# A change to a kernel

A Trainium2 kernel in raw Bass. Each change is traced through the code before it is run; then its result is given, and at the end why.

## The inputs

From the reference program:

~~~python
D_MODEL = 1024
BATCH = 1
SEQ = 256
DEPTH = 2
N_HEADS = 8
QK_NOPE_DIM = 128
QK_ROPE_DIM = 64
QK_DIM = QK_NOPE_DIM + QK_ROPE_DIM
V_HEAD_DIM = 128
Q_LORA_RANK = 384
KV_LORA_RANK = 256
ROPE_THETA = 10000.0
Q_BLOCK = 128
POOL_WINDOWS = (2, 4, 8, 16)
N_POOL_GROUPS = 4
POOL_GROUP_DIM = 128
POOL_DIM = N_POOL_GROUPS * POOL_GROUP_DIM
N_BRANCHES = 2
IN_DIM = POOL_DIM + Q_LORA_RANK + KV_LORA_RANK + QK_ROPE_DIM + N_BRANCHES * D_MODEL
SPLIT_POINTS = (POOL_DIM,
                POOL_DIM + Q_LORA_RANK,
                POOL_DIM + Q_LORA_RANK + KV_LORA_RANK,
                POOL_DIM + Q_LORA_RANK + KV_LORA_RANK + QK_ROPE_DIM)
D_FF = 2816
NORM_EPS = 1e-6
kernel_name = "macaron_gated_pool_mla_trunk"
_drawn_inputs = setup_inputs
def setup_inputs(seed: int = 0) -> dict:
    key = jax.random.key(seed)
    ks = jax.random.split(key, 24)
    f32 = jnp.float32
    def w(k, shape, fan_in):
        return jax.random.normal(k, shape, f32) * (fan_in ** -0.5)
    def gain(k, shape):
        return 1.0 + 0.02 * jax.random.normal(k, shape, f32)
    L, D = DEPTH, D_MODEL
    offsets = jax.random.randint(ks[1], (BATCH, 1), 0, 4096, dtype=jnp.int32)
    positions = offsets + jnp.arange(SEQ, dtype=jnp.int32)[None, :]
    return {
        "x": jax.random.normal(ks[0], (BATCH, SEQ, D), f32),
        "positions": positions,
        "norm_ffn1": gain(ks[2], (L, D)),
        "ffn1_up": w(ks[3], (L, D, 2 * D_FF), D),
        "ffn1_down": w(ks[4], (L, D_FF, D), D_FF),
        "norm_mix": gain(ks[5], (L, D)),
        "w_in": w(ks[6], (L, D, IN_DIM), D),
        "b_gate": 0.02 * jax.random.normal(ks[7], (L, N_BRANCHES * D), f32),
        "pool_maps": w(ks[8], (L, N_POOL_GROUPS, POOL_GROUP_DIM, POOL_GROUP_DIM), POOL_GROUP_DIM),
        "pool_scale": 1.0 + 0.1 * jax.random.normal(ks[9], (L, POOL_DIM), f32),
        "w_pool_proj": w(ks[10], (L, POOL_DIM, D), POOL_DIM),
        "q_latent_norm": gain(ks[11], (L, Q_LORA_RANK)),
        "w_uq": w(ks[12], (L, Q_LORA_RANK, N_HEADS * QK_DIM), Q_LORA_RANK),
        "kv_latent_norm": gain(ks[13], (L, KV_LORA_RANK)),
        "w_ukv": w(ks[14], (L, KV_LORA_RANK, N_HEADS * (QK_NOPE_DIM + V_HEAD_DIM)), KV_LORA_RANK),
        "w_attn_proj": w(ks[15], (L, N_HEADS * V_HEAD_DIM, D), N_HEADS * V_HEAD_DIM),
        "w_out": w(ks[16], (L, D, D), D),
        "norm_ffn2": gain(ks[17], (L, D)),
        "ffn2_up": w(ks[18], (L, D, 2 * D_FF), D),
        "ffn2_down": w(ks[19], (L, D_FF, D), D_FF),
        "final_norm": gain(ks[20], (D,)),
    }
def setup_inputs(seed=0):
    import zlib
    import numpy as np
    out = dict(_drawn_inputs(seed))
    spreads = {}
    factors = {'norm_ffn1': 4.667,
     'norm_mix': 4.07,
     'b_gate': 8.0,
     'q_latent_norm': 8.0,
     'kv_latent_norm': 8.0,
     'norm_ffn2': 5.67,
     'final_norm': 2.956}
    for name, (base, spread) in spreads.items():
        noise = np.random.default_rng([zlib.crc32(name.encode()), seed]).standard_normal(out[name].shape)
        drawn = base * np.exp(spread * noise) if base else spread * noise
        out[name] = __import__('jax').numpy.asarray(drawn.astype(out[name].dtype))
    for name, factor in factors.items():
        out[name] = (out[name] * factor).astype(out[name].dtype)
    return out
~~~

## The kernel

This version passes the check below. Parts that the changes do not touch are left out, as marked.

~~~python
import numpy as np
from contextlib import ExitStack
import concourse.bass as bass
from concourse import mybir
F32 = mybir.dt.float32
F32R = mybir.dt.float32r
I32 = mybir.dt.int32
ACT = mybir.ActivationFunctionType
ALU = mybir.AluOpType
AX = mybir.AxisListType
P = 128
S, D, DEPTH = 256, 1024, 2
TB = S // P
KD = D // P
HEADS, NOPE, ROPE, VD = 8, 128, 64, 128
QK = NOPE + ROPE
QR, KVR = 384, 256
# ... lines 18 to 21 left out
FF = 2816
# ... lines 23 to 27 left out
CH = 256
NCH = FF // CH
KCH = CH // P
GROUP = 2048
WARM, KEEP = 5, 3
RING = 3
N512 = 512
# ... lines 35 to 37 left out
QW = 2 * QK
FFN_GROUPS = 3 * NCH
M_Q, M_KV, M_POOL, M_G0, M_G1, M_G2, M_MAPS, M_G3 = 0, 2, 4, 6, 8, 10, 12, 13
M_PAIR = 15
M_PP = M_PAIR + 2 * PAIRS
M_AP = M_PP + 2
M_WO = M_AP + 4
MIX_GROUPS = M_WO + 4
MIX0 = FFN_GROUPS
# ... lines 47 to 52 stand in the diff
PI_LOW = float(np.nextafter(np.float32(np.pi), np.float32(0)))
ROT_STEPS = 4 + TB + 2 * 8 + 6
QN, QRO, KN, VV = range(4)
PART_ORDER = [(p, part) for p in range(2) for part in (QN, KN, VV, QRO)]
PART_ORDER += [(2, QN), (2, KN), (2, VV), (2, QRO), (3, QN), (3, KN), (3, QRO), (3, VV)]
GU_BANK, TR_BANK = 4, 6
NORM_T_BANK = ((6, 7), (0, 2))
MERGE_T_BANK = ((6, 7), (3, 1))
def shape_constants():
# ... lines 62 to 66 left out
    for g, w in enumerate(WINDOWS):
# ... lines 68 to 72 left out
    half = ROPE // 2
# ... lines 74 to 88 left out
class Event:
    def __init__(self, sem, per_layer, first=0):
        self.sem, self.per_layer, self.first = sem, per_layer, first
    def upto(self, layer, n):
        return layer * self.per_layer + (n + self.first)
def trunk(nc, x_in, positions, gains, ffn1_up, ffn1_down, w_in, b_gate, pool_maps, pool_scale,
          w_pool_proj, q_latent_norm, w_uq, kv_latent_norm, w_ukv, w_attn_proj, w_out,
          ffn2_up, ffn2_down, c_ident, c_causal, c_window, c_inv_count, c_rotary, out):
    with ExitStack() as ctx:
# ... lines 98 to 101 left out
        def event(name, per_layer, first=0):
            return Event(sem(name), per_layer, first)
        x = sb("x", [P, TB, D])
        xs = sb("xs", [P, TB, D])
        raw = sb("raw", [P, RING, GROUP])
        w_hi = sb("w_hi", [P, RING, GROUP], F32R)
        w_lo = sb("w_lo", [P, RING, GROUP], F32R)
        xT = sb("xT", [P, 2, KD, S], F32R)
        pair1 = sb("pair1", [P, 2, KD, S], F32R)
        small_T = sb("small_T", [P, 2, 4 * S], F32R)
        latT = sb("latT", [P, 2, 3 + 3, S], F32R)
        oT = sb("oT", [P, 2, HEADS, S], F32R)
# ... lines 114 to 116 left out
        scores = sb("scores", [P, 2, 3 * S])
# ... lines 118 to 123 left out
        rot = sb("rot", [P, 2 * S])
        pscale = sb("pscale", [P, DEPTH, PG])
        stat = sb("stat", [P, 32])
        psum = ctx.enter_context(nc.psum_tensor("psum", [P, 8, N512], F32))
        silu_sb = scores[:, 0, 0:TB * CH].rearrange("p (t n) -> p t n", t=TB)
# ... lines 129 to 134 stand in the diff
        kvlat_s = xs[:, 1, 0:TB * 3 * P].rearrange("p (t n) -> p t n", t=TB)
        rot_a = xs[:, 1, 3 * S:3 * S + TB * ROPE].rearrange("p (t n) -> p t n", t=TB)
        rot_b = xs[:, 1, 3 * S + TB * ROPE:3 * S + 2 * TB * ROPE].rearrange("p (t n) -> p t n", t=TB)
        qlT, kvT, krT = latT[:, :, 0:3, :], latT[:, :, 3:5, :], latT[:, :, 5, :]
        rot_f = rot[:, 0:S]
        rot_t = rot[:, S:2 * S].rearrange("p (t c n) -> p t c n", t=TB, c=2)
        def pair(p, part):
            if (p, part) == (2, VV):
                return oT[:, :, HEADS - 2:HEADS, :]
            buf = (xT, pair1)[p % 2]
# ... lines 145 to 164 left out
        loads_begun = sem("loads_begun")
        raw_landed = [sem(f"raw_landed{i}") for i in range(RING)]
# ... lines 167 to 178 left out
        w_hi_done = event("w_hi_done", GROUPS)
        w_lo_done = event("w_lo_done", GROUPS, RING)
        w_used = event("w_used", GROUPS, RING)
# ... lines 182 to 191 left out
        norm_lo = event("norm_lo", 3 * QUARTERS, QUARTERS)
        sq_done = event("sq_done", 3 * TB)
        ms_done = event("ms_done", 3 * TB)
        rstd_done = event("rstd_done", 3 * TB)
        gu_done = event("gu_done", 2 * NCH)
# ... lines 197 to 204 stand in the diff
        lat_ms = event("lat_ms", 2)
        lat_rstd, lat_scale = event("lat_rstd", 2), event("lat_scale", 2)
        lat_normed = event("lat_normed", 2)
        krot_step = event("krot_step", 4)
        lat_tr, lat_hi, lat_lo = event("lat_tr", 2 * TB), event("lat_hi", 2 * TB), event("lat_lo", 2 * TB)
# ... lines 210 to 224 left out
        ups, downs = (ffn1_up, ffn2_up), (ffn1_down, ffn2_down)
        def blk(t):
            return slice(t * P, (t + 1) * P)
        def flat(v, i):
            return v[:, i].rearrange("p a n -> p (a n)")
        def products(eng, L, ev, i, t, g):
            if t == 0:
                eng.wait_ge(ev.sem, ev.upto(L, i + 1))
            else:
                eng.wait_ge(w_used.sem, w_used.upto(L, g + 1))
# ... lines 235 to 240 left out
        def half(h):
            return slice(h * N512, (h + 1) * N512)
        def part_count(p, part):
            return PART_ORDER.index((p, part)) + 1
        def y_ready(eng, L, s, h, t):
            n = TB * h + t
            if s != 2:
                g = FFN_GROUPS if s == 1 else GROUPS
                if n == 3:
                    eng.wait_ge(w_used.sem, w_used.upto(L, g))
                else:
                    eng.wait_ge(y_done.sem, y_done.upto(L, (0 if s == 1 else 5) + n + 1))
            elif t == 0:
                eng.wait_ge(y_done.sem, y_done.upto(L, 3 + h + 1))
            else:
                eng.wait_ge(w_used.sem, w_used.upto(L, MIX0 + M_WO + 2 * h + 2))
# ... lines 257 to 263 stand in the diff
            return xs[:, p % 2, half(1)]
        def part_products(eng, L, p, part):
            products(eng, L, part_done, 2 * p + part // 2, part % 2, MIX0 + M_PAIR + 2 * p + part // 2)
        def banks(b):
            return psum[:, b:b + 2, :].rearrange("p b n -> p (b n)")
        def mix_source(m, L):
# ... lines 270 to 277 left out
            for c, m0 in enumerate((M_G0, M_G1, M_G2, M_G3)):
# ... lines 279 to 292 left out
        def split_pieces(m):
# ... lines 294 to 301 left out
            def src(a, b):
# ... lines 303 to 306 left out
            return [(dst(0, NOPE), src(0, NOPE)), (dst(2 * NOPE, ROPE), src(NOPE, QK))]
        block = ctx.enter_context(nc.Block())
        @block.sync
        def _(sp):
            def load(L, q, r, src, dst=None):
                if dst is None:
                    k, n = src.shape[1:]
                    dst = raw[:, r, 0:k * n].rearrange("p (k n) -> p k n", k=k)
                sp.wait_ge(w_lo_done.sem, w_lo_done.upto(L, RING * q + r + 1 - RING))
                sp.sem_inc(loads_begun, 1)
                sp.dma_start(dst, src).then_inc(raw_landed[r], 16)
            def load_up(L, f, q, r, j, a):
                src = ups[f][L, a * 4 * P:(a + 1) * 4 * P, :].rearrange("(k p) (u n) -> p k u n", p=P, u=2)
# ... lines 320 to 325 stand in the diff
                src = ups[0][0, a * 4 * P:(a + 1) * 4 * P, :].rearrange("(k p) (u n) -> p k u n", p=P, u=2)
                dst = raw[:, a, :].rearrange("p (k u n) -> p k u n", k=4, u=2)
                for k in range(4):
                    sp.dma_start(dst[:, k], src[:, k, :, 0:CH]).then_inc(first_landed[a][k], 16)
            def ffn(L, f):
                q0 = f * FFN2_0 // RING
                if L == 0 and f == 0:
                    load_first(0)
                    for t in range(TB):
                        sp.dma_start(x[:, t, half(1)], x_in[0, blk(t), half(1)]).then_inc(x_landed[1][t], 16)
                    load_first(1)
# ... lines 337 to 353 stand in the diff
                ffn(L, 0)
                for m in range(MIX_GROUPS):
                    load(L, (MIX0 + m) // RING, m % RING, mix_source(m, L))
                ffn(L, 1)
            out_v = out.rearrange("b (t p) d -> p (b t) d", p=P)
            for t in range(TB):
                for h in range(2):
                    sp.wait_ge(out_rows[h], t + 1)
                    sp.dma_start(out_v[:, t, half(h)], xs[:, t, half(h)]).then_inc(out_landed, 16)
            sp.wait_ge(out_landed, 16 * TB * 2)
        @block.gpsimd
        def _(pool):
            def broadcast(dst, src, landed):
                return pool.dma_start(dst, src.to_broadcast(list(dst.shape))).then_inc(landed, 16)
# ... lines 368 to 370 left out
            def load_tables():
                pool.wait_ge(act_done.sem, act_done.upto(0, 4 * TB))
# ... lines 373 to 381 left out
            def rsqrt(dst, src, width, done):
                return pool.tensor_tensor(dst, src, half_neg[:, 0:width], ALU.pow).then_inc(done.sem, 1)
# ... lines 384 to 399 left out
            def rotary_angles():
# ... lines 401 to 404 left out
                for t in range(TB):
                    cols = slice(S + t * P, S + (t + 1) * P)
# ... lines 407 to 441 left out
            def rest(L):
# ... lines 443 to 482 left out
        def _(act):
            def split(L, q, r, m=None, twos=0):
                per_layer = GROUPS // RING + 2 * UPS[r]
                act.wait_ge(raw_landed[r], (L * per_layer + q + 1 + twos - (2 if r < 2 else 0)) * 16)
                act.wait_ge(w_used.sem, w_used.upto(L, RING * q + r + 1 - RING))
                for dst, src in split_pieces(m):
                    last = act.activation(dst(w_hi[:, r, :]), src(raw[:, r, :]), ACT.Copy)
                last.then_inc(w_hi_done.sem, 1)
# ... lines 491 to 495 left out
            def first_norm(h, t):
# ... lines 497 to 500 left out
                act.activation(xT[:, 0, 4 * h:4 * h + 4, blk(t)], first_x(h, t), ACT.Copy).then_inc(norm_hi.sem, 1)
# ... lines 502 to 508 left out
            def begin():
                act.sem_inc(w_hi_done.sem, 1)
                act.wait_ge(gain_turned, 1)
                act.activation(gain_T, psum[:, 1, 0:KD], ACT.Copy).then_inc(gain_kept, 1)
# ... lines 513 to 531 left out
            def high(L, after, n, dst, src, done):
                act.wait_ge(after.sem, after.upto(L, n))
                act.activation(dst, src, ACT.Copy).then_inc(done.sem, 1)
# ... lines 535 to 541 left out
            def norm_one(L, s, h, t):
                high(L, norm_tr, quarter(s, h, t), xT[:, 0, 4 * h:4 * h + 4, blk(t)],
                     tr_view(NORM_T_BANK[h][t]), norm_hi)
            def norm(L, s, h):
                for t in range(TB):
                    norm_one(L, s, h, t)
            def rstd(t):
                return stat[:, NRS + t:NRS + t + 1]
            def silu(L, f, j):
# ... lines 551 to 577 stand in the diff
                    split(L + 1, 0, 0, None, 1)
                hidden(L, f, j)
            def operands(L, p, which):
                for part in which:
                    src = psum[:, 2 + part, :]
                    if part == QRO:
                        high(L, rope_done, p + 1, flat(pair(p, part), 0), rope_rows(p), part_hi)
# ... lines 585 to 588 left out
                    act.activation(flat(pair(p, part), 0), src, ACT.Copy).then_inc(part_hi.sem, 1)
# ... lines 590 to 596 left out
            def softmax(L, p):
# ... lines 598 to 600 left out
                for i, (cols, bank) in enumerate(zip(ROWS, (6, 6, 7, 7))):
                    n = cols.stop - cols.start
                    src = psum[:, bank, (i % 2) * n:(i % 2 + 1) * n]
# ... lines 604 to 615 left out
            def latent_squares(L, i):
                done, m, bank, dst, n = ((q_done, M_Q, 4, qlat_s, QR), (kv_done, M_KV, 2, kvlat_s, KVR))[i]
# ... lines 618 to 750 left out
        def _(dve):
            def mul_add(dst, a, c, b):
                return dve.scalar_tensor_tensor(out=dst, in0=a, scalar=c, in1=b, op0=ALU.mult, op1=ALU.add)
            def times(dst, a, b):
                return dve.tensor_tensor(dst, a, b, ALU.mult)
            def minus(dst, a, b):
                return dve.tensor_tensor(dst, a, b, ALU.subtract)
            def split(L, q, r, m=None):
                dve.wait_ge(w_hi_done.sem, w_hi_done.upto(L, RING * q + r + 1))
                for dst, src in split_pieces(m):
                    last = minus(dst(w_lo[:, r, :]), src(raw[:, r, :]), dst(w_hi[:, r, :].bitcast(F32)))
                last.then_inc(w_lo_done.sem, 1)
# ... lines 763 to 767 left out
            def low(L, high_done, n, dst, src, hi, done):
                dve.wait_ge(high_done.sem, high_done.upto(L, n))
                minus(dst, src, hi.bitcast(F32)).then_inc(done.sem, 1)
# ... lines 771 to 787 left out
            def rstd(t):
                return stat[:, NRS + t:NRS + t + 1]
# ... lines 790 to 866 left out
            def last_rows():
                dve.wait_ge(gain_landed, DEPTH * 3 * 16)
                for t in range(TB):
                    for h in range(2):
# ... lines 871 to 873 left out
                        else:
                            dve.wait_ge(w_used.sem, w_used.upto(DEPTH - 1, GROUPS))
                        mul_add(x[:, t, half(h)], psum[:, 2 * t + h, :], 0.5, x[:, t, half(h)]).then_inc(final_x, 1)
# ... lines 877 to 881 left out
                times(xs[:, 1, half(1)], x[:, 1, half(1)], gain[:, half(1)]).then_inc(final_last, 1)
# ... lines 883 to 885 left out
                dve.tensor_scalar(xs[:, 1, half(1)], xs[:, 1, half(1)], rstd(1), None, ALU.mult).then_inc(out_rows[1], 1)
            def final_mean(t):
                part, ms = stat[:, LMS + t:LMS + t + 1], stat[:, NMS + t:NMS + t + 1]
                dve.wait_ge(final_sq, 2 * t + 2)
                dve.tensor_scalar(part, stat[:, LSQ + 2 * t:LSQ + 2 * t + 1], 1.0 / D, EPS,
                                  ALU.mult, ALU.add).then_inc(final_part, 1)
                dve.wait_ge(final_part, t + 1)
                mul_add(ms, stat[:, LSQ + 2 * t + 1:LSQ + 2 * t + 2], 1.0 / D, part).then_inc(final_ms, 1)
            def final_scale(t, h):
                dve.wait_ge(final_rstd, t + 1)
                dve.scalar_tensor_tensor(out=xs[:, t, half(h)], in0=x[:, t, half(h)], scalar=rstd(t),
                                         in1=gain[:, half(h)], op0=ALU.mult, op1=ALU.mult).then_inc(out_rows[h], 1)
            def into_ffn2(L):
# ... lines 899 to 906 left out
                update(L, 2, 1, 1)
                norm_low(L, 2, 1, 0)
                split(L, FFN2_0 // RING, 2)
                norm_low(L, 2, 1, 1)
# ... lines 911 to 943 stand in the diff
                    dve.wait_ge(bias_landed, (L + 1) * 16 * TB)
                    products(dve, L, gate_done, c, t, MIX0 + (M_G0, M_G1, M_G2, M_G3)[c] + 1)
                    mul_add(g, psum[:, t, :], rstd(t), g).then_inc(gate_biased.sem, 1)
            def latent_norm(L, i):
                bank, dst, n, g0 = ((4, qlat_s, QR, 0), (2, kvlat_s, KVR, QR))[i]
                dve.wait_ge(lat_scale.sem, lat_scale.upto(L, i + 1))
                dve.wait_ge(latg_landed, (L + 1) * 32)
                for t in range(TB):
                    c = LRS + 2 * i + t
                    last = dve.scalar_tensor_tensor(out=dst[:, t, 0:n], in0=psum[:, bank + t, 0:n],
                                                    scalar=stat[:, c:c + 1], in1=lat_gain[:, g0:g0 + n],
                                                    op0=ALU.mult, op1=ALU.mult)
                last.then_inc(lat_normed.sem, 1)
            def latent_mean_squares(L, i):
                n = (QR, KVR)[i]
                dve.wait_ge(lat_sq.sem, lat_sq.upto(L, 2 * i + 2))
                dve.tensor_scalar(stat[:, LMS + 2 * i:LMS + 2 * i + 2], stat[:, LSQ + 2 * i:LSQ + 2 * i + 2],
                                  1.0 / n, EPS, ALU.mult, ALU.add).then_inc(lat_ms.sem, 1)
            def rotate_key(L):
# ... lines 963 to 973 left out
                dve.tensor_tensor(k, rot_a, rot_b, ALU.add).then_inc(krot_step.sem, 1)
# ... lines 975 to 984 left out
            def pool_scale_rows(L, i):
                products(dve, L, pool_done, 0, i, MIX0 + M_MAPS)
                src = banks(6)
# ... lines 988 to 992 left out
                else:
                    scale = pscale[:, bass.ds(L, 1), :].rearrange("p l g -> p (l g)")
# ... lines 995 to 1001 left out
            def operands(L, p, which):
                for part in which:
                    src = psum[:, 2 + part, :]
                    if part == QRO:
                        src = rope_rows(p)
                    low(L, part_hi, part_count(p, part), flat(pair(p, part), 1), src, flat(pair(p, part), 0), part_lo)
            def scale(L, p):
# ... lines 1009 to 1015 left out
            def maxima(L, p):
# ... lines 1017 to 1020 left out
                for i, (bank, n) in enumerate(((6, S), (6, S), (7, P), (7, P))):
                    src = psum[:, bank, (i % 2) * n:(i % 2 + 1) * n]
# ... lines 1023 to 1037 left out
            def gate_b(L, n):
                for t in range(TB):
                    cols = slice(n * N512, (n + 1) * N512)
# ... lines 1041 to 1147 left out
        def _(pe):
            def passes(dst, a_hi, a_lo, b_hi, b_lo, first, last):
                nc.tensor.matmul(dst, a_hi, b_hi, start=first, stop=False)
                nc.tensor.matmul(dst, a_hi, b_lo, start=False, stop=False)
                return nc.tensor.matmul(dst, a_lo, b_hi, start=False, stop=last)
            def wait(ev, L, n):
                pe.wait_ge(ev.sem, ev.upto(L, n))
            def weights(L, q, r):
                wait(w_lo_done, L, RING * q + r + 1)
                return w_hi[:, r, :], w_lo[:, r, :]
# ... lines 1158 to 1165 left out
            def turn_norm(L, s, h, t):
                if h:
                    wait(normed_late[t], L, s)
                else:
                    wait(normed, L, normed_count(s, t))
                tiles(psum[:, NORM_T_BANK[h][t], :], xs[:, t, half(h)], 4, norm_tr)
            def turn_merged(L, h, t):
                wait(merged, L, TB * h + t + 1)
                tiles(psum[:, MERGE_T_BANK[h][t], :], xs[:, t, half(h)], 4, mrg_tr)
            def project(w, width, bank, a, stat_T, halves, done=None, before=None, piece=None):
                hi, lo = w
                for t in range(TB):
                    if before is not None:
                        before(t)
                    for k in range(4):
                        if piece is not None and t == 0:
                            piece(k)
                        cols = slice(k * width, (k + 1) * width)
                        last = passes(psum[:, bank[t], 0:width], stat_T[:, 0, 4 * a + k, blk(t)],
                                      stat_T[:, 1, 4 * a + k, blk(t)], hi[:, cols], lo[:, cols],
                                      first=(a == 0 and k == 0), last=(a == halves - 1 and k == 3))
                    if t == 0 and done is not None:
                        last.then_inc(done.sem, 1)
                last.then_inc(w_used.sem, 1)
            def first_product(L, s, w0, w1, width, bank, done, piece=(None, None)):
                def first_half(t):
                    if t == 1:
                        turn_norm(L, s, 1, 0)
                    wait(norm_lo, L, quarter(s, 0, t))
# ... lines 1195 to 1198 left out
                project(w, width, bank, 1, xT, 2, done, before=lambda t: wait(norm_lo, L, quarter(s, 1, t)), piece=piece[1])
            def turn_first(h, t):
                pe.wait_ge(x_landed[h][t], 16)
                tiles(psum[:, NORM_T_BANK[h][t], :], x[:, t, half(h)], 4, norm_tr)
            def whole_products(bank):
                for t in range(TB):
                    if t == 1:
                        turn_first(1, 0)
                    wait(normed, 0, t + 1 - TB)
                    for k in range(4):
                        if t == 0:
                            pe.wait_ge(first_landed[0][k], 16)
                        if k == 2:
                            turn_first(t, 1)
                        last = nc.tensor.matmul(psum[:, bank[t], :], first_x(0, t)[:, k, :],
                                                raw[:, 0, k * N512:(k + 1) * N512], start=(k == 0), stop=False)
# ... lines 1215 to 1231 stand in the diff
                        between(i)
                    for k in range(KCH):
# ... lines 1234 to 1244 stand in the diff
                if f == 0 and L == 0:
                    whole_products(gu)
                    def next_piece(k):
                        if k < 3:
                            pe.wait_ge(first_lo, k + 1)
                        else:
                            wait(w_lo_done, 0, 2)
                    project((w_hi[:, 1, :], w_lo[:, 1, :]), N512, gu, 1, xT, 2, gu_done,
                            before=lambda t: wait(norm_lo, 0, quarter(0, 1, t)), piece=next_piece)
                elif f == 0:
# ... lines 1255 to 1277 stand in the diff
                    down(L, f, q0 + NCH - 1, 2, NCH - 1, turn_next)
                    turn_norm(L, 2 * f + 1, 0, 1)
            def free(L, p, part):
                if p and part == QRO:
                    wait(rope_in, L, p)
                elif p:
                    wait(part_lo, L, part_count(p - 1, part))
            def pair_queries(L, p):
                hi, lo = mix_weights(L, M_PAIR + 2 * p)
                for part, tile0, count in ((QN, 0, 2), (QRO, 2, 1)):
                    free(L, p, part)
                    for i in range(count):
                        for k in range(3):
                            cols = slice(k * QW + (tile0 + i) * P, k * QW + (tile0 + i + 1) * P)
                            last = passes(psum[:, 2 + part, i * S:(i + 1) * S], hi[:, cols], lo[:, cols],
# ... lines 1293 to 1295 left out
                last.then_inc(w_used.sem, 1)
            def pair_keys(L, p):
                hi, lo = mix_weights(L, M_PAIR + 2 * p + 1)
                free(L, p, KN)
                for i in range(2):
                    for k in range(2):
                        cols = slice(k * N512 + i * 2 * P, k * N512 + i * 2 * P + P)
# ... lines 1303 to 1313 left out
                last.then_inc(w_used.sem, 1)
            def pair_scores(L, p):
                wait(part_lo, L, part_count(p, QRO))
                if p:
                    wait(exp_done, L, p)
                else:
                    wait(pool_scaled, L, 2)
                q, qr, k = pair(p, QN), pair(p, QRO), pair(p, KN)
                for t, bank, n in ((1, 6, S), (0, 7, P)):
                    for i in range(2):
                        dst = psum[:, bank, i * n:(i + 1) * n]
                        passes(dst, q[:, 0, i, blk(t)], q[:, 1, i, blk(t)], k[:, 0, i, 0:n], k[:, 1, i, 0:n],
                               first=True, last=False)
                        last = passes(dst, qr[:, 0, i, blk(t)], qr[:, 1, i, blk(t)], krT[:, 0, 0:n], krT[:, 1, 0:n],
                                      first=False, last=True)
# ... lines 1329 to 1352 left out
            def latent(L, i):
                bank, src = ((4, qlat_s), (2, kvlat_s))[i]
# ... lines 1355 to 1370 left out
            def pool_mix(L):
                hi, lo = mix_weights(L, M_MAPS)
# ... lines 1373 to 1486 left out
~~~

## The check

Each version is built for the chip and then run in the instruction-level simulator with its race detector on. The run must end, and the outputs must be finite and agree with the reference within bounds. A version can fail by a data race, a semaphore race, a deadlock, NaN or inf, wrong values, a read of memory that it has not written, or a refusal by the build. The simulator fills memory that was never written with NaN and refuses most reads of bytes that still belong to an earlier tile.

## Change 1, to the kernel above

~~~diff
--- before.py
+++ after.py
@@ -47,6 +47,15 @@
 FFN2_0 = FFN_GROUPS + MIX_GROUPS
 GROUPS = 2 * FFN_GROUPS + MIX_GROUPS
 UPS = (NCH, 1, NCH - 1)
+SEVEN = NCH - 2
+A11, A21, A12, A22, S1, S3, S2, S4 = range(8)
+B11, B12, B21, B22 = range(4)
+T1, T3, T2, T4 = range(4)
+PLAIN, SUMS = 0, 1
+FIRST = ((A11, PLAIN, B11, 4), (A12, PLAIN, B21, 0))
+SECOND = ((S4, PLAIN, B22, 1), (S1, SUMS, T1, 5), (S3, SUMS, T3, 7))
+THIRD = ((S2, SUMS, T2, 6), (A22, SUMS, T4, 2))
+WORK_BANK = 3
 assert GROUPS % RING == 0 and FFN2_0 % RING == 0 and FFN_GROUPS % RING == 0
 ROUND = 1.5 * 2.0 ** 23
 TWO_PI = (6.28125, float(np.float32(0.0019350051879882812)), 3.0199159819344e-07)
@@ -129,6 +138,10 @@
         act_sb = scores[:, 1, 0:TB * CH].rearrange("p (t n) -> p t n", t=TB)
         tmp = scores[:, :, :].rearrange("p a n -> p (a n)")[:, 0:PG * S]
         poolT = oT[:, :, 0:PG, :]
+        tsum = xs[:, :, :].rearrange("p a n -> p (a n)")
+        tsum_hi, tsum_lo = (oT[:, i, :, :].rearrange("p a n -> p (a n)") for i in range(2))
+        m1, u2, u3 = (tsum[:, i * N512:(i + 1) * N512] for i in range(3))
+        hidT, hid_sums = scores[:, :, 2 * S:3 * S], rot[:, :].rearrange("p (a n) -> p a n", a=2)
         mixT = xp[:, :, :].rearrange("p s (g t) -> p s g t", g=PG)
         xpt = xp[:, :, :].rearrange("p s (t n) -> p s t n", t=TB)
         qlat_s = xs[:, 0, 0:TB * QR].rearrange("p (t n) -> p t n", t=TB)
@@ -197,8 +210,16 @@
         silu_done = event("silu_done", 2 * NCH * TB)
         act_done = event("act_done", 2 * NCH * TB)
         hid_tr = event("hid_tr", 2 * NCH)
-        hid_hi = event("hid_hi", 2 * NCH)
-        hid_lo = event("hid_lo", 2 * NCH)
+        hid_hi = event("hid_hi", 2)
+        hid_lo = event("hid_lo", 2)
+        hid_copied = event("hid_copied", 2 * (SEVEN + 1))
+        plainA_hi, plainA_lo = event("plainA_hi", 2 * (SEVEN + 1)), event("plainA_lo", 2 * (SEVEN + 1))
+        sumA_step = event("sumA_step", 2 * 3 * SEVEN)
+        sumA_hi, sumA_lo = event("sumA_hi", 2 * SEVEN), event("sumA_lo", 2 * SEVEN)
+        plainB_hi, plainB_lo = event("plainB_hi", 2 * SEVEN), event("plainB_lo", 2 * SEVEN)
+        sumB_step = event("sumB_step", 2 * 3 * SEVEN)
+        sumB_hi, sumB_lo = event("sumB_hi", 2 * 2 * SEVEN), event("sumB_lo", 2 * 2 * SEVEN)
+        m1_copied, joined = event("m1_copied", 2), event("joined", 2 * 8)
         y_done = event("y_done", 3 + 2 + 3)
         q_done, kv_done, xp_done = event("q_done", 1), event("kv_done", 1), event("xp_done", 1)
         lat_sq = event("lat_sq", 2 * TB)
@@ -257,7 +278,19 @@
         def tr_view(bank):
             return psum[:, bank, :].rearrange("p (k n) -> p k n", k=4)
         def hid_cols(j):
-            return slice(KCH * S, 2 * KCH * S) if isinstance(j, int) and j == NCH - 1 else slice(0, KCH * S)
+            return slice(KCH * S, 2 * KCH * S) if j == NCH - 1 else slice(0, KCH * S)
+        def gu_bank(j, t):
+            if not isinstance(j, int) or 2 <= j < NCH - 1:
+                return WORK_BANK
+            return {0: (4, 5), 1: (WORK_BANK, 7), NCH - 1: (WORK_BANK, 4)}[j][t]
+        def tr_bank(j):
+            return TR_BANK if isinstance(j, int) and j in (0, NCH - 1) else WORK_BANK
+        def quad(v, i):
+            return v[:, i * N512:(i + 1) * N512]
+        def hid_tile(v, i):
+            return v[:, i % 4 // 2, i % 2 * P:(i % 2 + 1) * P]
+        def two(v):
+            return v.rearrange("p (a n) -> p a n", a=2)
         def gu_group(f, j):
             return f * FFN2_0 + (1 if isinstance(j, int) and j == 0 else 3 * j)
         def rope_rows(p):
@@ -320,6 +353,11 @@
                 dst = raw[:, r, :].rearrange("p (k u n) -> p k u n", k=4, u=2)
                 load(L, q, r, src[:, :, 0, bass.ds(j * CH, CH)], dst[:, :, 0, :])
                 sp.dma_start(dst[:, :, 1, :], src[:, :, 1, bass.ds(j * CH, CH)]).then_inc(raw_landed[r], 16)
+            def load_seven(L, f, q, j):
+                sp.wait_ge(sumB_step.sem, sumB_step.upto(L, (f * SEVEN + j - 1) * 3 + 3))
+                sp.sem_inc(loads_begun, 1)
+                sp.dma_start(raw[:, 1, :].rearrange("p (k n) -> p k n", k=KCH),
+                             downs[f][L, bass.ds(j * CH, CH), :].rearrange("(k p) n -> p k n", p=P)).then_inc(raw_landed[1], 16)
             def load_down(L, f, q, r, j):
                 load(L, q, r, downs[f][L, bass.ds(j * CH, CH), :].rearrange("(k p) n -> p k n", p=P))
             def load_first(a):
@@ -337,17 +375,15 @@
                 else:
                     load_up(L, f, q0, 0, 0, 0)
                     load_up(L, f, q0, 1, 0, 1)
-                begun = 1
+                load_up(L, f, q0, 2, 1, 0)
                 if L == 0 and f == 0:
-                    begun = 2
-                    load_up(L, f, q0, 2, 1, 0)
                     sp.wait_ge(whole_done, 1)
-                    load_up(L, f, q0 + 1, 0, 1, 1)
-                    load_down(L, f, q0 + 1, 1, 0)
-                with nc.sync.Fori(begun, NCH) as j:
+                load_up(L, f, q0 + 1, 0, 1, 1)
+                load_down(L, f, q0 + 1, 1, 0)
+                with nc.sync.Fori(2, NCH) as j:
                     load_up(L, f, q0 + j - 1, 2, j, 0)
                     load_up(L, f, q0 + j, 0, j, 1)
-                    load_down(L, f, q0 + j, 1, j - 1)
+                    load_seven(L, f, q0 + j, j - 1)
                 load_down(L, f, q0 + NCH - 1, 2, NCH - 1)
             sp.dma_start(first_gain, gains[0:1, :].rearrange("o (k n) -> (o k) n", k=KD)).then_inc(gain_row_landed, 16)
             for L in range(DEPTH):
@@ -551,27 +587,67 @@
                 if isinstance(j, int) and j == 0:
                     act.wait_ge(rstd_done.sem, rstd_done.upto(L, 2 * TB * f + TB))
                 for t in range(TB):
-                    products(act, L, gu_done, f * NCH + j, t, gu_group(f, j))
-                    act.activation(silu_sb[:, t, :], psum[:, GU_BANK + t, 0:CH], ACT.Silu,
-                                   scale=rstd(t)).then_inc(silu_done.sem, 1)
+                    silu_rows(L, f, j, t)
+            def silu_rows(L, f, j, t):
+                products(act, L, gu_done, f * NCH + j, t, gu_group(f, j))
+                act.activation(silu_sb[:, t, :], psum[:, gu_bank(j, t), 0:CH], ACT.Silu,
+                               scale=rstd(t)).then_inc(silu_done.sem, 1)
             def hidden(L, f, j):
                 high(L, hid_tr, f * NCH + j + 1, small_T[:, 0, hid_cols(j)], psum[:, TR_BANK, :], hid_hi)
+            def copy_hidden(L, f, j):
+                if not (isinstance(j, int) and j == 0):
+                    act.wait_ge(plainA_lo.sem, plainA_lo.upto(L, f * (SEVEN + 1) + j))
+                high(L, hid_tr, f * NCH + j + 1, hidT, two(psum[:, tr_bank(j), :]), hid_copied)
+            def plainA(L, f, d):
+                if not (isinstance(d, int) and d == 0):
+                    act.wait_ge(w_used.sem, w_used.upto(L, RING * (f * FFN2_0 // RING + d) + 2))
+                high(L, hid_copied, f * (SEVEN + 1) + d + 1, two(small_T[:, 0, 0:N512]), hidT, plainA_hi)
+            def sumA(L, f, d):
+                high(L, sumA_step, (f * SEVEN + d) * 3 + 3, two(small_T[:, 0, N512:2 * N512]), hid_sums, sumA_hi)
+            def plainB(L, f, d):
+                q = f * FFN2_0 // RING + d + 1
+                act.wait_ge(raw_landed[1], (L * (GROUPS // RING + 2 * UPS[1]) + q - 1 + (f + 1) * UPS[1]) * 16)
+                act.wait_ge(w_used.sem, w_used.upto(L, RING * q + 2 - RING))
+                act.activation(quad(w_hi[:, 1, :], B11), quad(raw[:, 1, :], B11), ACT.Copy)
+                act.activation(w_hi[:, 1, B21 * N512:], raw[:, 1, B21 * N512:], ACT.Copy).then_inc(plainB_hi.sem, 1)
+            def sumB(L, f, d):
+                for i, steps in enumerate((1, 3)):
+                    cols = slice(2 * i * N512, 2 * (i + 1) * N512)
+                    act.wait_ge(sumB_step.sem, sumB_step.upto(L, (f * SEVEN + d) * 3 + steps))
+                    last = act.activation(tsum_hi[:, cols], tsum[:, cols], ACT.Copy)
+                    last.then_inc(sumB_hi.sem, 1)
+                act.sem_inc(w_hi_done.sem, 1)
             def ffn(L, f):
                 q0 = f * FFN2_0 // RING
                 u0, u2 = f * UPS[0], f * UPS[2]
                 silu(L, f, 0)
                 split(L, q0 + 1, 0, None, u0 + 2)
-                with nc.scalar.Fori(1, NCH - 1) as j:
-                    split(L, q0 + j, 1, None, (f + 1) * UPS[1])
-                    hidden(L, f, j - 1)
+                plainB(L, f, 0)
+                copy_hidden(L, f, 0)
+                plainA(L, f, 0)
+                sumB(L, f, 0)
+                sumA(L, f, 0)
+                split(L, q0 + 1, 2, None, u2 + 2)
+                silu(L, f, 1)
+                split(L, q0 + 2, 0, None, u0 + 3)
+                copy_hidden(L, f, 1)
+                with nc.scalar.Fori(2, NCH - 1) as j:
+                    plainA(L, f, j - 1)
+                    plainB(L, f, j - 1)
+                    sumA(L, f, j - 1)
+                    silu_rows(L, f, j, 0)
+                    sumB(L, f, j - 1)
                     split(L, q0 + j, 2, None, u2 + j + 1)
-                    silu(L, f, j)
+                    silu_rows(L, f, j, 1)
                     split(L, q0 + j + 1, 0, None, u0 + j + 2)
+                    copy_hidden(L, f, j)
                 j = NCH - 1
+                plainA(L, f, SEVEN)
+                high(L, plainA_hi, f * (SEVEN + 1) + SEVEN + 1, m1, psum[:, 4, :], m1_copied)
                 split(L, q0 + j, 1, None, (f + 1) * UPS[1])
-                hidden(L, f, j - 1)
+                silu_rows(L, f, j, 0)
                 split(L, q0 + j, 2, None, u2 + UPS[2])
-                silu(L, f, j)
+                silu_rows(L, f, j, 1)
                 if f == 0:
                     split_mix(L, 0)
                 elif L < DEPTH - 1:
@@ -911,33 +987,118 @@
                 mean_squares(L, 2)
             def hidden_product(L, f, j):
                 for t in range(TB):
-                    n = (f * NCH + j) * TB + t + 1
-                    dve.wait_ge(silu_done.sem, silu_done.upto(L, n))
-                    dve.scalar_tensor_tensor(out=act_sb[:, t, :], in0=psum[:, GU_BANK + t, CH:2 * CH], scalar=rstd(t),
-                                             in1=silu_sb[:, t, :], op0=ALU.mult, op1=ALU.mult).then_inc(act_done.sem, 1)
+                    hidden_rows(L, f, j, t)
+            def hidden_rows(L, f, j, t):
+                n = (f * NCH + j) * TB + t + 1
+                dve.wait_ge(silu_done.sem, silu_done.upto(L, n))
+                dve.scalar_tensor_tensor(out=act_sb[:, t, :], in0=psum[:, gu_bank(j, t), CH:2 * CH], scalar=rstd(t),
+                                         in1=silu_sb[:, t, :], op0=ALU.mult, op1=ALU.mult).then_inc(act_done.sem, 1)
             def hidden(L, f, j):
-                low(L, hid_hi, f * NCH + j + 1, small_T[:, 1, hid_cols(j)], psum[:, TR_BANK, :],
+                low(L, hid_hi, f + 1, small_T[:, 1, hid_cols(j)], psum[:, TR_BANK, :],
                     small_T[:, 0, hid_cols(j)], hid_lo)
+            def half_split(L, q, r, i):
+                if i == 0:
+                    dve.wait_ge(w_hi_done.sem, w_hi_done.upto(L, RING * q + r + 1))
+                cols = slice(i * GROUP // 2, (i + 1) * GROUP // 2)
+                last = minus(w_lo[:, r, cols], raw[:, r, cols], w_hi[:, r, cols].bitcast(F32))
+                if i:
+                    last.then_inc(w_lo_done.sem, 1)
+            def plainA(L, f, d):
+                low(L, plainA_hi, f * (SEVEN + 1) + d + 1, two(small_T[:, 1, 0:N512]), hidT,
+                    two(small_T[:, 0, 0:N512]), plainA_lo)
+            def addA(L, f, d):
+                n = (f * SEVEN + d) * 3
+                tile = lambda i: hid_tile(hidT if i < 4 else hid_sums, i)
+                dve.wait_ge(hid_copied.sem, hid_copied.upto(L, f * (SEVEN + 1) + d + 1))
+                if not (isinstance(d, int) and d == 0):
+                    dve.wait_ge(sumA_lo.sem, sumA_lo.upto(L, f * SEVEN + d))
+                dve.tensor_tensor(tile(S1), tile(A21), tile(A22), ALU.add)
+                minus(tile(S3), tile(A11), tile(A21)).then_inc(sumA_step.sem, 1)
+                dve.wait_ge(sumA_step.sem, sumA_step.upto(L, n + 1))
+                minus(tile(S2), tile(S1), tile(A11)).then_inc(sumA_step.sem, 1)
+                dve.wait_ge(sumA_step.sem, sumA_step.upto(L, n + 2))
+                minus(tile(S4), tile(A12), tile(S2)).then_inc(sumA_step.sem, 1)
+            def sumA(L, f, d):
+                low(L, sumA_hi, f * SEVEN + d + 1, two(small_T[:, 1, N512:2 * N512]), hid_sums,
+                    two(small_T[:, 0, N512:2 * N512]), sumA_lo)
+            def plainB(L, f, d):
+                dve.wait_ge(plainB_hi.sem, plainB_hi.upto(L, f * SEVEN + d + 1))
+                minus(quad(w_lo[:, 1, :], B11), quad(raw[:, 1, :], B11), quad(w_hi[:, 1, :], B11).bitcast(F32))
+                rest = slice(B21 * N512, GROUP)
+                minus(w_lo[:, 1, rest], raw[:, 1, rest], w_hi[:, 1, rest].bitcast(F32)).then_inc(plainB_lo.sem, 1)
+            def addB(L, f, d):
+                n = (f * SEVEN + d) * 3
+                b = raw[:, 1, :].rearrange("p (k c n) -> p k c n", k=2, c=2)
+                dve.wait_ge(plainB_hi.sem, plainB_hi.upto(L, f * SEVEN + d + 1))
+                if not (isinstance(d, int) and d == 0):
+                    dve.wait_ge(sumB_lo.sem, sumB_lo.upto(L, (f * SEVEN + d) * 2))
+                minus(tsum[:, 0:2 * N512].rearrange("p (c n) -> p c n", c=2), b[:, :, 1, :],
+                      b[:, 0, :, :]).then_inc(sumB_step.sem, 1)
+                dve.wait_ge(sumB_step.sem, sumB_step.upto(L, n + 1))
+                minus(quad(tsum, T2), b[:, 1, 1, :], quad(tsum, T1)).then_inc(sumB_step.sem, 1)
+                dve.wait_ge(sumB_step.sem, sumB_step.upto(L, n + 2))
+                minus(quad(tsum, T4), b[:, 1, 0, :], quad(tsum, T2)).then_inc(sumB_step.sem, 1)
+            def sumB(L, f, d):
+                for i in range(2):
+                    cols = slice(2 * i * N512, 2 * (i + 1) * N512)
+                    dve.wait_ge(sumB_hi.sem, sumB_hi.upto(L, (f * SEVEN + d) * 2 + i + 1))
+                    minus(tsum_lo[:, cols], tsum[:, cols], tsum_hi[:, cols].bitcast(F32)).then_inc(sumB_lo.sem, 1)
+                dve.wait_ge(sumB_lo.sem, sumB_lo.upto(L, (f * SEVEN + d) * 2 + 2))
+                dve.sem_inc(w_lo_done.sem, 1)
+            def into_x(L, f, n, t, h, src, after):
+                dve.wait_ge(joined.sem, joined.upto(L, 8 * f + after))
+                mul_add(x[:, t, half(h)], src, 0.5, x[:, t, half(h)]).then_inc(joined.sem, 1)
+            def join_first(L, f):
+                dve.wait_ge(w_used.sem, w_used.upto(L, RING * (f * FFN2_0 // RING + SEVEN) + 2))
+                into_x(L, f, 1, 0, 0, psum[:, 4, :], 0)
+                dve.wait_ge(m1_copied.sem, m1_copied.upto(L, f + 1))
+                dve.tensor_tensor(u2, psum[:, 6, :], m1, ALU.add).then_inc(joined.sem, 1)
+                dve.wait_ge(joined.sem, joined.upto(L, 8 * f + 2))
+                dve.tensor_tensor(u3, psum[:, 7, :], u2, ALU.add).then_inc(joined.sem, 1)
+                into_x(L, f, 4, 0, 1, u2, 2)
+            def join_second(L, f):
+                into_x(L, f, 5, 1, 0, u3, 3)
+                into_x(L, f, 6, 0, 1, psum[:, 5, :], 4)
+                into_x(L, f, 7, 1, 1, u3, 3)
+                into_x(L, f, 8, 1, 1, psum[:, 5, :], 7)
             def ffn(L, f):
                 q0 = f * FFN2_0 // RING
                 hidden_product(L, f, 0)
                 split(L, q0 + 1, 0)
-                with nc.vector.Fori(1, NCH - 1) as j:
-                    split(L, q0 + j, 1)
-                    hidden(L, f, j - 1)
-                    split(L, q0 + j, 2)
-                    hidden_product(L, f, j)
+                plainB(L, f, 0)
+                addB(L, f, 0)
+                addA(L, f, 0)
+                plainA(L, f, 0)
+                sumB(L, f, 0)
+                sumA(L, f, 0)
+                hidden_product(L, f, 1)
+                split(L, q0 + 1, 2)
+                split(L, q0 + 2, 0)
+                with nc.vector.Fori(2, NCH - 1) as j:
+                    addA(L, f, j - 1)
+                    plainA(L, f, j - 1)
+                    plainB(L, f, j - 1)
+                    sumA(L, f, j - 1)
+                    hidden_rows(L, f, j, 0)
+                    addB(L, f, j - 1)
+                    sumB(L, f, j - 1)
+                    half_split(L, q0 + j, 2, 0)
+                    hidden_rows(L, f, j, 1)
+                    half_split(L, q0 + j, 2, 1)
                     split(L, q0 + j + 1, 0)
                 j = NCH - 1
+                plainA(L, f, SEVEN)
+                join_first(L, f)
+                hidden_rows(L, f, j, 0)
                 split(L, q0 + j, 1)
-                hidden(L, f, j - 1)
+                join_second(L, f)
+                hidden_rows(L, f, j, 1)
                 split(L, q0 + j, 2)
-                hidden_product(L, f, j)
+                hidden(L, f, j)
                 if f == 0:
                     split_mix(L, 0)
                 elif L < DEPTH - 1:
                     split(L + 1, 0, 0)
-                hidden(L, f, j)
             def gate(L, c):
                 for t in range(TB):
                     g = gates[:, t, c * N512:(c + 1) * N512]
@@ -1215,17 +1376,21 @@
                 last.then_inc(whole_done, 1)
                 nc.tensor.sem_inc(w_used.sem, 1)
             def turn_hidden(L, f, j):
-                for t in range(TB):
-                    wait(act_done, L, (f * NCH + j) * TB + t + 1)
+                wait(act_done, L, (f * NCH + j) * TB + TB)
+                for t in range(TB):
                     for k in range(KCH):
-                        last = nc.tensor.transpose(psum[:, TR_BANK, k * S + t * P:k * S + (t + 1) * P],
+                        last = nc.tensor.transpose(psum[:, tr_bank(j), k * S + t * P:k * S + (t + 1) * P],
                                                    act_sb[:, t, k * P:(k + 1) * P], ident[:, :])
                 last.then_inc(hid_tr.sem, 1)
             def down(L, f, q, r, j, between=None):
                 hi, lo = weights(L, q, r)
                 at = hid_cols(j).start
-                wait(hid_lo, L, f * NCH + j + 1)
-                first, final = isinstance(j, int) and j == 0, isinstance(j, int) and j == NCH - 1
+                final = j == NCH - 1
+                if final:
+                    wait(hid_lo, L, f + 1)
+                else:
+                    wait(plainA_lo, L, (f + 1) * (SEVEN + 1))
+                    wait(act_done, L, (f * NCH + NCH - 1) * TB + 1)
                 order = [(t, n) for n in range(2) for t in range(TB)] if final and not (f and L == DEPTH - 1) else [(t, n) for t in range(TB) for n in range(2)]
                 for i, (t, n) in enumerate(order):
                     if i and between is not None:
@@ -1234,11 +1399,31 @@
                         cols = slice(k * D + n * N512, k * D + (n + 1) * N512)
                         tile = slice(at + k * S + t * P, at + k * S + (t + 1) * P)
                         last = passes(psum[:, 2 * t + n, :], small_T[:, 0, tile], small_T[:, 1, tile],
-                                      hi[:, cols], lo[:, cols], first=(first and k == 0),
+                                      hi[:, cols], lo[:, cols], first=(not final and (t, n, k) == (1, 1, 0)),
                                       last=(final and k == KCH - 1))
                     if final and i < 3:
                         last.then_inc(y_done.sem, 1)
                 last.then_inc(w_used.sem, 1)
+            def seven(d, which):
+                for a, kind, b, bank in which:
+                    hi, lo = ((w_hi[:, 1, :], w_lo[:, 1, :]), (tsum_hi, tsum_lo))[kind]
+                    tile = slice(a * P, (a + 1) * P)
+                    last = passes(psum[:, bank, :], small_T[:, 0, tile], small_T[:, 1, tile], quad(hi, b), quad(lo, b),
+                                  first=(isinstance(d, int) and d == 0),
+                                  last=(isinstance(d, int) and d == SEVEN - 1 and bank >= 4))
+                return last
+            def up_rows(L, f, j, t):
+                q0 = f * FFN2_0 // RING
+                for a, (q, r) in enumerate(((q0 + j - 1, 2), (q0 + j, 0))):
+                    hi, lo = weights(L, q, r)
+                    for k in range(4):
+                        cols = slice(k * N512, (k + 1) * N512)
+                        last = passes(psum[:, gu_bank(j, t), :], xT[:, 0, 4 * a + k, blk(t)], xT[:, 1, 4 * a + k, blk(t)],
+                                      hi[:, cols], lo[:, cols], first=(a == 0 and k == 0), last=(a == 1 and k == 3))
+                    if t:
+                        last.then_inc(w_used.sem, 1)
+                if t == 0:
+                    last.then_inc(gu_done.sem, 1)
             def ffn(L, f):
                 q0 = f * FFN2_0 // RING
                 gu = (GU_BANK, GU_BANK + 1)
@@ -1255,23 +1440,52 @@
                     first_product(L, 0, lambda: weights(L, 0, 0), lambda: weights(L, 0, 1), N512, gu, gu_done)
                 else:
                     first_product(L, 2, lambda: weights(L, q0, 0), lambda: weights(L, q0, 1), N512, gu, gu_done)
-                def chunk(j, between=None):
-                    w = weights(L, q0 + j - 1, 2)
-                    project(w, N512, gu, 0, xT, 2,
-                            before=lambda t: wait(act_done, L, (f * NCH + j - 1) * TB + t + 1))
-                    turn_hidden(L, f, j - 1)
-                    project(weights(L, q0 + j, 0), N512, gu, 1, xT, 2, gu_done)
-                    down(L, f, q0 + j, 1, j - 1, between)
+                def second_chunk():
+                    banks = (gu_bank(1, 0), gu_bank(1, 1))
+                    project(weights(L, q0, 2), N512, banks, 0, xT, 2)
+                    turn_hidden(L, f, 0)
+                    project(weights(L, q0 + 1, 0), N512, banks, 1, xT, 2, gu_done)
+                    wait(plainA_lo, L, f * (SEVEN + 1) + 1)
+                    wait(plainB_lo, L, f * SEVEN + 1)
+                    seven(0, FIRST)
+                    wait(sumA_lo, L, f * SEVEN + 1)
+                    wait(w_lo_done, L, RING * (q0 + 1) + 2)
+                    wait(act_done, L, (f * NCH + 1) * TB + TB)
+                    seven(0, SECOND)
+                    turn_hidden(L, f, 1)
+                    seven(0, THIRD).then_inc(w_used.sem, 1)
+                def chunk(j):
+                    d = j - 1
+                    wait(hid_copied, L, f * (SEVEN + 1) + d + 1)
+                    up_rows(L, f, j, 0)
+                    wait(plainA_lo, L, f * (SEVEN + 1) + d + 1)
+                    wait(plainB_lo, L, f * SEVEN + d + 1)
+                    seven(d, FIRST)
+                    wait(act_done, L, (f * NCH + j) * TB + 1)
+                    up_rows(L, f, j, 1)
+                    wait(sumA_lo, L, f * SEVEN + d + 1)
+                    wait(w_lo_done, L, RING * (q0 + j) + 2)
+                    seven(d, SECOND)
+                    turn_hidden(L, f, j)
+                    seven(d, THIRD).then_inc(w_used.sem, 1)
+                def last_chunk():
+                    j = NCH - 1
+                    wait(hid_copied, L, (f + 1) * (SEVEN + 1))
+                    up_rows(L, f, j, 0)
+                    wait(joined, L, 8 * f + 2)
+                    up_rows(L, f, j, 1)
+                    down(L, f, q0 + j, 1, j - 1, turn_last)
                 def turn_last(i):
                     if i == 2:
                         turn_hidden(L, f, NCH - 1)
                 def turn_next(i):
                     if i == 3:
                         turn_norm(L, 2 * f + 1, 0, 0)
-                chunk(1)
-                with nc.tensor.Fori(2, NCH - 1) as j:
+                second_chunk()
+                with nc.tensor.Fori(2, NCH - 2) as j:
                     chunk(j)
-                chunk(NCH - 1, turn_last)
+                chunk(NCH - 2)
+                last_chunk()
                 if f and L == DEPTH - 1:
                     down(L, f, q0 + NCH - 1, 2, NCH - 1)
                 else:
~~~

### Trace

1. The diff in order.
   - Constants: `SEVEN` = 9 (NCH = 2816/256 = 11), tile names, bank table, `WORK_BANK` 3.
   - Views: `tsum` over all of `xs`, `tsum_hi/lo` over `oT`, `hidT` over `scores[:, :, 512:768]`, `hid_sums` over all 512 columns of `rot`, and `m1/u2/u3` in `tsum`.
   - Events: `hid_hi/lo` become 2 per layer; `hid_copied`, `plainA/B`, `sumA/B`, `m1_copied` and `joined` are new.
   - Helpers: `gu_bank`, `tr_bank`, `quad`, `hid_tile`.
   - sync: `load_seven` and a new load loop.
   - ACT: copies and high parts. DVE: sums, low parts, joins.
   - PE: `seven`, `up_rows`, and the split into second, middle and last chunks.

2. Is the seven-product algebra right? The transposed tile order k*S+t*P gives A11, A21, A12, A22 = 0..3, as named. S1=A21+A22, S3=A11-A21, S2=S1-A11, S4=A12-S2. `b` is (k, c, n), so the first `minus` gives T1=B12-B11 and T3=B22-B12; then T2=B22-T1, and T4=B21-T2 (sign turned). Banks: 4=A11B11, 0=A12B21, 1=S4B22, 5=S1T1, 7=S3T3, 6=S2T2, 2=A22T4. The joins add bank 4 to (0,0), u2 and bank 5 to (0,1), u3 to (1,0), u3 and bank 5 to (1,1). All four quadrants are correct.

3. PSUM start flags: d=0 starts banks 4, 0, 1, 5, 7, 6 and 2. Later `down` continues banks 0..2 and starts bank 3 at (1,1,0). The Trainium skill's PSUM page says a start clears bits over the whole bank, so bank 3's earlier work must be finished. `wait(act_done, L, (f * NCH + NCH - 1) * TB + 1)` covers chunk 10's row 0 in bank 3. Row 1 of chunk 10 uses bank 4 after `wait(joined, L, 8 * f + 2)`, by which time M1 has been read twice. This closes.

4. Does `load_seven` wait on itself? The loop value j=2 passes 1, so the wait is (0+1-1)*3+3 = 3, the steps of d=0. At j=10 it passes 9 and waits 27, the steps of d=8. Since `addB` waits `plainB_hi` and DVE reads `raw` in its queue before the last step, slot 1 is free. The landed count in `plainB`, q-1+(f+1)*UPS[1], equals the old formula for r=1.

5. Do the bare `sem_inc` increments outrun work? `act.sem_inc(w_hi_done.sem, 1)` stands after a wait for `sumB_step` of this d, and DVE issues that only after its split of the previous group. `dve.sem_inc(w_lo_done.sem, 1)` waits `sumB_lo` first. PE takes `plainB_lo` for the plain weights and `w_lo_done` for the sums. Counts remain one per group.

6. Middle trip j=5, d=4. PE waits `hid_copied` 5, fills bank 3 with row 0, and runs FIRST after `plainA_lo` 5. ACT reaches `silu_rows(5,0)` after `sumA(4)`; DVE reaches `hidden_rows(5,0)` after its `sumA(4)`. PE then overwrites bank 3 with row 1 after `act_done`. ACT's split of slot 2 waits for the release that `up_rows(5,1)` gives, and that needs row 0 only. After both rows, `turn_hidden` reuses bank 3, and the next chunk waits for `hid_copied`. No cycle appears. The last trip, `chunk(9)`, has d=8 as an int, so the last flags hold.

7. Reuse of operands: `hidT` is overwritten after `plainA_lo`, which follows `addA` on DVE. `hid_sums` is rewritten after `sumA_lo`. `small_T` and `tsum_hi` wait `w_used` of the former d through `plainA`/`plainB` on ACT. `m1` overwrites T1 only after `plainA(SEVEN)` waits for chunk 9's release, which implies `sumB_lo`. These accesses are ordered among ACT, DVE and PE.

8. Who else owns `rot`? The kernel names `rot_f = rot[:, 0:S]` and `rot_t = rot[:, S:2 * S]` with shape (t, c=2, 64). These have the shape of rotary tables for the feature and token layouts. `hid_sums = rot[:, :]` covers both entirely. DVE's `addA` writes it for d=0..8 in every ffn, starting with layer 0's ffn1.

9. When are the tables written? gpsimd's `load_tables` begins with `pool.wait_ge(act_done.sem, act_done.upto(0, 4 * TB))`, so after chunk 3 of layer 0's ffn1. `rotary_angles()` takes no layer argument; it runs `for t in range(TB)` with `cols = slice(S + t * P, S + (t + 1) * P)`, exactly `rot`'s token half. The fixed `ROT_STEPS` count (4+2+16+6 = 28) also fits one computation. Its body and its call site are left out.

10. Does anything keep Pool and DVE apart on these bytes? After `act_done` 8, DVE still has d=3..8 to do: `tile(S1)`, `tile(S3)`, `tile(S2)` and `tile(S4)` into `rot`. The waits in front of them are `hid_copied`, `sumA_lo` and `sumA_step`, signalled by ACT or DVE. No printed new wait on ACT or DVE names a rotary step, and the diff has no gpsimd hunk. The existing Pool wait names chunk 3, which is no boundary of the new use of `rot`. As the Trainium skill's architecture page states, engines are independent and only semaphores order them, so Pool's table writes and DVE's sums can overlap. The finding stands unless the omitted angle code sits behind a later wait.

11. Suppose the omitted code did delay the tables past ffn1. Layer 0's ffn2 and layer 1's ffn1 still run `addA` over `rot` before layer 1's mix. A table computed once would then hold S-sums when layer 1 rotates queries and keys: wrong values even without an overlap. Only a recomputation per layer would escape, and the argument-free function and single count speak against it.

12. Ranking: the product algebra, banks, counts and slot reuse close. The open fault is `hid_sums` laid over `rot`. It is met first in layer 0's ffn1, where Pool's writes of `rot` and DVE and ACT accesses to `hid_sums` have no ordering edge, which the race detector should report. Damage to layer 1's rotation is the later consequence. A data race is the forecast, with some doubt for the omitted Pool lines.

Verdict before the run: it fails with a data race (chance of passing: 17 in 100).

### Result

The version failed with a data race.

~~~text
PsumBankConflict: PSUM bank conflict (core 0): DVE READ(psum) and the earlier Activation READ(psum) both use PSUM bank 4, partitions 0-31, and nothing orders them: the earlier instruction is Activation instruction #123 and engine DVE is only synchronized with Activation instructions through #122.
Prior Instruction I-918 : ACT Activation wait:S[plainA_hi]>=10 out=[dt.float32@xs_set:[[2048, 128], [1, 512]]] in=[dt.float32@psum_set+2048:[[4096, 128], [1, 512]], 0, 1, 0] func=ActivationFunctionType.Copy  update:S[m1_copied]++1
Current Instruction I-2114 : DVE TensorScalarPtr wait:S[joined]>=0 out=[dt.float32@x_set:[[2048, 128], [1, 512]]] in=[dt.float32@psum_set+2048:[[4096, 128], [1, 512]], 0.5, dt.float32@x_set:[[2048, 128], [1, 512]]] op0=AluOpType.mult reverse0=False op1=AluOpType.add reverse1=False apply_transpose=False is_tensor_scalar_addr=False is_scalar_tensor_tensor=True is_tensor_tensor_scan=False negate_second_output=False  update:S[joined]++1
~~~

## Trying a fix

Activation instruction #123 copies bank 4 to `m1` (`m1_copied`); DVE I-2114 reads bank 4 for `x`. This is layer 0's ffn1: `plainA_hi` needs 0 * 10 + 9 + 1 = 10. `join_first` waits for chunk 9's `w_used`, which orders both reads after TensorE but not against each other. The added line `into_x(L, f, 1, 0, 0, psum[:, 4, :], 0)` then waits only for `joined` 0, which always holds. The wait for `m1_copied` comes one line too late, before `u2`. Two reads of one bank by different engines also collide. DVE must wait for the copy before its read; moving the existing wait up supplies that with no new semaphore. The other joins read banks 5, 6 and 7, which Activation does not read then.

~~~diff
--- before.py
+++ after.py
@@ -1051,6 +1051,6 @@
             def join_first(L, f):
                 dve.wait_ge(w_used.sem, w_used.upto(L, RING * (f * FFN2_0 // RING + SEVEN) + 2))
+                dve.wait_ge(m1_copied.sem, m1_copied.upto(L, f + 1))
                 into_x(L, f, 1, 0, 0, psum[:, 4, :], 0)
-                dve.wait_ge(m1_copied.sem, m1_copied.upto(L, f + 1))
                 dve.tensor_tensor(u2, psum[:, 6, :], m1, ALU.add).then_inc(joined.sem, 1)
                 dve.wait_ge(joined.sem, joined.upto(L, 8 * f + 2))
~~~

DVE now reads bank 4 only after the Activation copy completes. That copy needs `plainA_hi` and chunk 9's release, neither of which needs `join_first`, so no cycle arises. Counts stay the same, and `joined` 2 still covers both reads before TensorE refills bank 4. The remaining risk is `hid_sums` over `rot`: the run reached the end of ffn1 without a report there, but a table computed only once would still spoil layer 1. Chance of passing: 66 in 100.

The patched version passed the check.

The run confirms that moving the `m1_copied` wait ahead of the first `into_x` cures the conflict: DVE reads bank 4 only after Activation's copy, and no second fault showed. The patched version was not run on a chip. It keeps the whole change and gives up only the overlap of that `x` update with the copy. The forecast's doubt over `rot` rested on left-out lines; the check bore out no fault there.

## Why change 1 failed

The deciding rule comes from the Trainium skill's PSUM page: two engines must not access one bank and quadrant together, two reads included. Before the change, DVE's reads of `GU_BANK` and the bank after it in `hidden_product` waited for ACT's `silu_done`. A chip could give wrong results if the reads overlap in time: the page reports that colliding ScalarE and VectorE reads raise error 1004 and mostly return wrong data. This kernel was not run on one.

The trace in hindsight. The data race was forecast for a wrong cause: Pool against DVE on `rot`. Step 3 met the deciding lines and missed the conflict. It noted that "M1 has been read twice" and ended "This closes", having checked PE against the readers but not ACT's read against DVE's.

Step 12's "the product algebra, banks, counts and slot reuse close" is false for bank 4. Its claim that the `rot` accesses "have no ordering edge" does not hold up either: the patched version keeps `hid_sums` on `rot` and passes the check. Step 10's conclusion that Pool's table writes and DVE's sums "can overlap" falls with it, and step 11's feared "wrong values" did not appear in the check. Steps 9 to 11 rested on left-out lines; how those order or recompute the tables is not printed.

To carry over. When a change lets two engines access the same PSUM bank and quadrant, even if both only read, look for waits that order the two accesses against each other, directly or through another engine; ordering both after the matmul that filled the bank is not enough.
